# A change to a kernel

A Trainium2 kernel in raw Bass. Each change is traced through the code before it is run; then its result is given, and at the end why.

## The inputs

From the reference program:

~~~python
D_MODEL = 1024
BATCH = 1
SEQ = 256
DEPTH = 2
N_A_LAYERS = DEPTH // 2
N_B_LAYERS = DEPTH - N_A_LAYERS
D_SSM = D_MODEL
SSM_GROUP = 16
N_GROUPS = D_SSM // SSM_GROUP
STATE = 64
N_HEADS = 16
HEAD_DIM = 64
D_ATT = N_HEADS * HEAD_DIM
D_FF = 2816
CONV_W = 3
Q_BLOCK = 128
EPS = 1e-6
DT_MIN = 1e-3
DT_MAX = 1e-1
N_HEADS_A = 16
N_KV_A = 4
HEAD_DIM_A = 64
WINDOW = 128
N_HEADS_B = 8
KEY_DIM_B = 128
VAL_DIM_B = 128
CONV_K = 4
CHUNK = 64
NUM_BUCKETS = 32
MAX_DISTANCE = 128
DN_ALPHA = (2 * DEPTH) ** 0.25
DN_BETA = (8 * DEPTH) ** -0.25
LN_EPS = 1e-5
NORM_EPS = 1e-6
NEG_INF = -1e30
Q_A = N_HEADS_A * HEAD_DIM_A
KV_W = N_KV_A * HEAD_DIM_A
QK_B = N_HEADS_B * KEY_DIM_B
V_B = N_HEADS_B * VAL_DIM_B
CONV_CH = 2 * QK_B + V_B
SPLIT_SIZES = (Q_A, KV_W, KV_W, CONV_CH, N_HEADS_B, N_HEADS_B, V_B, 2 * D_MODEL)
N_IN = sum(SPLIT_SIZES)
SPLIT_POINTS = tuple(int(s) for s in np.cumsum(SPLIT_SIZES)[:-1])
_drawn_inputs = setup_inputs
def setup_inputs(seed=0):
    out = dict(first_inputs(seed))
    for name, value in second_inputs(seed + 1).items():
        if name != "x":
            out[name + "_2"] = value
    return out
def setup_inputs(seed=0):
    import zlib
    import numpy as np
    out = dict(_drawn_inputs(seed))
    spreads = {}
    factors = {'norm_mix': 5.139,
     'norm_ffn': 2.668,
     'norm_kv': 5.112,
     'norm_final': 2.723,
     'ssm_a_re': 8.0,
     'ssm_b_re': 3.231,
     'ssm_b_im': 3.204,
     'ssm_c_re': 3.255,
     'ssm_c_im': 3.207,
     'ffn_conv_b': 7.917,
     'dn_norm_g_2': 6.942,
     'sinks_2': 8.0,
     'rel_bias_2': 3.131}
    for name, (base, spread) in spreads.items():
        noise = np.random.default_rng([zlib.crc32(name.encode()), seed]).standard_normal(out[name].shape)
        drawn = base * np.exp(spread * noise) if base else spread * noise
        out[name] = __import__('jax').numpy.asarray(drawn.astype(out[name].dtype))
    for name, factor in factors.items():
        out[name] = (out[name] * factor).astype(out[name].dtype)
    return out
~~~

## The kernel

This version passes the check below. Parts that the changes do not touch are left out, as marked.

~~~python
import math
from contextlib import ExitStack
import numpy as np
import concourse.bass as bass
from concourse import mybir
F32 = mybir.dt.float32
F32R = mybir.dt.float32r
ALU = mybir.AluOpType
ACT = mybir.ActivationFunctionType
AX_X = mybir.AxisListType.X
P = 128
SEQ = 256
D = 1024
KT = D // P
# ... lines 15 to 23 left out
GROUPS, GH, ST = 64, 16, 64
PAIRS = GROUPS // 2
# ... lines 26 to 28 left out
RING = 4
HEADS, HD = 16, 64
# ... lines 31 to 39 left out
PK, PN = 4, 512
RAW, SPL = 2, 3
TRP = 4
# ... lines 43 to 51 left out
C_ID, C_LE, C_GE, C_GT, C_ONE = (i * P for i in range(5))
# ... lines 53 to 97 left out
def plan():
    panels, gemms = [], {}
# ... lines 100 to 107 left out
        gemms[name] = cols
# ... lines 109 to 143 left out
def build(nc, T, out):
    panels, gemms = plan()
    n_panels = len(panels)
    es = ExitStack()
    with es:
        def sb(name, shape, dt=F32, stack=es):
            return stack.enter_context(nc.sbuf_tensor(name, shape, dt))
        sems = {}
        def sem(name):
            if name not in sems:
                sems[name] = es.enter_context(nc.semaphore(name))
            return sems[name]
        raw = sb("raw", [P, RAW, PK, PN])
        w_hi = sb("w_hi", [P, SPL, PK, PN], F32R)
        w_lo = sb("w_lo", [P, SPL, PK, PN], F32R)
# ... lines 159 to 164 stand in the diff
        cst = sb("cst", [P, N_CONST])
        cols = sb("cols", [P, 6, 104])
        bdw_hi = sb("bdw_hi", [P, DEPTH, KT, 16], F32R)
        bdw_lo = sb("bdw_lo", [P, DEPTH, KT, 16], F32R)
# ... lines 169 to 177 left out
        ident = const(C_ID)
        xT_hi, xT_lo = xT[:, :, 0, :], xT[:, :, 1, :]
# ... lines 180 to 185 left out
        CT = sb("CT", [P, 2, PAIRS, GH], F32, s1)
        Kbd = sb("Kbd", [P, 2, Q, P], F32, s1)
        tmpv = sb("tmpv", [P, 2, 1024], F32, s1)
        Dsel = sb("Dsel", [P, 8, GH], F32, s1)
        s1c = ExitStack()
# ... lines 191 to 197 stand in the diff
        s1a.close()
        s1b = ExitStack()
        E = sb("E", [P, 2, PAIRS, 8, 8], F32, s1b)
        s1b.close()
        s1.close()
        stage = uT[:, 0:3, :].rearrange("p a (b c) -> p (a b) c", c=P)
        c_n = gb[:, :, :].rearrange("p r (f d s) -> p r f d s", f=8, d=2)
# ... lines 205 to 213 left out
        par = tb_flat[:, 0:12 * PAIRS].rearrange("p (q k) -> p q k", k=PAIRS)
        ftab = tb_flat[0:HEADS, 12 * PAIRS:12 * PAIRS + P]
# ... lines 216 to 283 left out
        acc = [es.enter_context(nc.psum_tensor(f"acc{i}", [P, 1024], F32)) for i in range(2)]
        turn_banks = [es.enter_context(nc.psum_tensor(f"trp{i}", [P, 1024], F32)) for i in range(2)]
        trp = [turn_banks[i // 2][:, 512 * (i % 2):512 * (i % 2) + 512] for i in range(TRP)]
        ftab_d = nc.dram_tensor("ftab_d", (HEADS, P, P), F32, kind="Internal").ap()
        raw_loaded = [sem(f"raw_loaded{i}") for i in range(RAW)]
        hi_ready, lo_ready, panel_used = sem("hi_ready"), sem("lo_ready"), sem("panel_used")
        acc_ready = sem("acc_ready")
        acc_freed = [sem("acc_freed0"), sem("acc_freed1")]
        use, filled = {}, {}
        n_use = n_fill = 0
        def uses(name, count, gemm=None):
            nonlocal n_use, n_fill
            use[name] = n_use
            for j in range(count):
                if gemm:
                    filled[n_use] = (panel_used, gemms[gemm][j][-1] + 1)
                else:
                    n_fill += 1
                    filled[n_use] = (acc_ready, n_fill)
                n_use += 1
# ... lines 304 to 306 left out
        def up_uses(name):
            nonlocal n_use
            use[name] = n_use
            for j, ps in enumerate(gemms[name]):
# ... lines 311 to 314 left out
                for _ in range(2 if j in MERGED else 1):
                    filled[n_use] = (panel_used, ps[-1] + 1)
                    n_use += 1
        def place(name, j):
# ... lines 319 to 329 stand in the diff
        up_uses("up0"), gemm_uses("down0")
        spots = {}
        def turn_spot(name, k):
            spots[name] = k, 1 + sum(at == k for at, _ in spots.values())
        gemm_uses("q"), gemm_uses("k")
        uses("z0", 1), turn_spot("z1", 0), turn_spot("z2", 1), uses("z3", 1)
# ... lines 336 to 368 left out
        def y_tiles(f, n=1):
            return A4(use["y"] + f // 4)[:, f % 4:f % 4 + n]
        def wait_filled(eng, u):
            eng.wait_ge(*filled[u])
        def freed(u):
            return acc_freed[u % 2], 1
        tsplits = {}
        def tsplit_no(name):
# ... lines 377 to 383 stand in the diff
                tsplit_no(f"{name}_{i}")
        norms = {n: i for i, n in enumerate(
            ["mix0", "ffn0", "mix1", "ffn1", "final"] + [f"ln{j}_{i}" for i in range(DEPTH) for j in range(3)])}
        naturals = {n: i for i, n in enumerate(["final"] + [f"ln{j}_{i}" for i in range(DEPTH) for j in range(3)])}
# ... lines 388 to 409 left out
        def A4(u, f=4):
            return acc[u % 2][:, :].rearrange("p (n t) -> p n t", n=f)
# ... lines 412 to 432 left out
        def bc(ap, axis, n):
            a = ap.unsqueeze(axis)
            shape = list(a.shape)
            shape[axis] = n
            return a.to_broadcast(shape)
# ... lines 438 to 445 left out
        def wait_evacuated(eng, u):
            eng.wait_ge(acc_freed[u % 2], u // 2 + 1)
# ... lines 448 to 453 left out
        def _(sp):
# ... lines 455 to 462 left out
            def output_map():
                for r, name in enumerate(("ssm_c_re", "ssm_c_im")):
                    for dup in range(2):
                        sp.dma_start(c_n[:, r, :, dup, :], T[name][0].rearrange("(f q) h p -> (q h) f p", q=8)).then_inc(sem("ssm_c_in"), 16)
# ... lines 467 to 473 left out
            for p, (w, index, k0, kt, (c0, c1)) in enumerate(panels):
# ... lines 475 to 485 left out
                if p >= RAW:
                    sp.wait_ge(lo_ready, p - RAW + 1)
# ... lines 488 to 491 left out
                if c1 == c0 + half:
                    sp.dma_start(slot, src[:, :, c0:c0 + PN]).then_inc(raw_loaded[p % RAW], 32)
                else:
                    sp.dma_start(slot[:, :, 0:half], src[:, :, c0:c0 + half]).then_inc(raw_loaded[p % RAW], 16)
                    sp.dma_start(slot[:, :, half:PN], src[:, :, c1:c1 + half]).then_inc(raw_loaded[p % RAW], 16)
# ... lines 497 to 502 left out
        def _(pool):
# ... lines 504 to 514 left out
            def inverse_root(name):
                for t in range(TT):
                    one = slice(t, t + 1)
# ... lines 518 to 523 stand in the diff
                if name == "final":
                    pool.dma_start(gb[:, 0, :], T["norm_final"].partition_broadcast(P)).then_inc(sem("gain_in"), 32)
                else:
# ... lines 527 to 529 left out
            def natural(name, before):
                n = naturals[name]
                pool.wait_ge(lo_ready, gemms[before][0][0] + SPL)
# ... lines 533 to 541 left out
                pool.sem_inc(sem("xnat_ready"), 1)
# ... lines 543 to 549 left out
            for i in range(DEPTH):
                inverse_root(f"ln0_{i}")
                natural(f"ln0_{i}", f"win{i}")
                for c in range(PORTIONS):
                    hs, n = slice(c * PORTION, (c + 1) * PORTION), PORTIONS * i + c
                    pool.wait_ge(lo_ready, gemms[f"win{i}"][0][0] + SPL + 2 + c)
# ... lines 556 to 559 left out
                    tt(biasL[:, hs, :], biasL[:, hs, :], bc(const(C_NEGU), 1, PORTION), ALU.add).then_inc(sem("bias_ready"), 1)
# ... lines 561 to 573 left out
        def _(act):
            step = Steps(act, "act_steps")
            A = nc.scalar.activation
            act.dma_start(ident, T["const_masks"][:, C_ID:C_ID + P]).then_inc(sem("ident_in"), 16)
# ... lines 578 to 584 left out
            def split_hi(p):
                if p >= n_panels:
                    return
                act.wait_ge(raw_loaded[p % RAW], 32 * (p // RAW + 1))
                if p >= SPL:
                    act.wait_ge(panel_used, p - SPL + 1)
                kt = panels[p][3]
                A(w_hi[:, p % SPL, 0:kt, :], raw[:, p % RAW, 0:kt, :], ACT.Copy).then_inc(hi_ready, 1)
# ... lines 593 to 601 left out
            def tsplit(name, gain=None, bias=None, groups=range(4), to=xT):
                to_hi = to[:, :, 0, :]
                for g in groups:
                    n = 4 * tsplits[name] + g
                    act.wait_ge(sem("turned"), n + 1)
                    tr = trp[n % TRP][:, :].rearrange("p (k t) -> p k t", k=2)
                    if gain is None:
                        A(to_hi[:, 2 * g:2 * g + 2, :], tr, ACT.Copy).then_inc(sem("xhi_ready"), 2)
                        continue
                    for k in range(2):
# ... lines 612 to 616 left out
                        ins.then_inc(sem("xhi_ready"), 1)
            def ffn(f):
                def gate(j, u):
# ... lines 620 to 623 left out
                    if j in MERGED:
                        act.wait_ge(panel_used, gemms[f"up{f}"][j][-1] + 1)
                        for half, v in enumerate(bank_parts(f"up{f}", j)):
                            A(folds[:, j % 2, 2 * half:2 * half + 2], v[:, :, 1], ACT.Copy).then_inc(sem("fold_copied"), 1)
# ... lines 628 to 640 left out
                def hidden(j, u):
# ... lines 642 to 645 left out
                    A(hT_hi[:, 2 * j:2 * j + 2, :], hbuf[:, (f * 11 + j) % 2], ACT.Copy).then_inc(sem("hhi_ready"), 1)
                gemm(f"up{f}", gate, hidden)
                gemm(f"down{f}", lambda j, u: None)
            u = use["par"]
            wait_filled(act, u)
            step(A(par[:, 0:2, :], acc[u % 2][:, 0:2 * PAIRS].rearrange("p (q k) -> p q k", q=2), ACT.Copy))
# ... lines 652 to 658 stand in the diff
                n = sum(q[1] for q in parts)
                ins = A(cols[:, i, 0:n], acc[u % 2][:, i * P:i * P + n], ACT.Copy)
                if i < 5:
                    step(ins)
# ... lines 663 to 684 stand in the diff
                    of = A4(u).rearrange("p f (c q j) -> p j f q c", c=8, q=8)
                    for at in range(Q):
                        ins = A(uT[:, 4 * j:4 * j + 4, at * NC_:at * NC_ + NC_].rearrange("p f (q c) -> p f q c", c=8), of[:, at], ACT.Copy)
# ... lines 688 to 692 left out
            def token_lags(half, ks):
                fs = slice(4 * half, 4 * half + 4)
                for k in ks:
                    for lag in range(Q):
# ... lines 697 to 732 stand in the diff
                    act.wait_ge(sem("Bm_ready"), 4)
# ... lines 734 to 740 stand in the diff
                driven(f)
                if f % 2:
                    turned_inputs(f + 3)
                    turned_inputs(f + 4)
            for f in range(4, 8):
                driven(f)
            split_hi(4)
            split_hi(5)
            act.wait_ge(sem("K_ready"), 4)
            A(lags.rearrange("p f l h -> p (f l h)"), trp[0][:, :], ACT.Copy).then_inc(sem("lags_ready"), 1)
            act.wait_ge(sem("masks_in"), 16)
            act.wait_ge(sem("lags_ready"), 1)
            def within(h):
# ... lines 754 to 757 left out
                for g in range(8):
                    A(Kbds[h % 2][:, :, :, g * GH:g * GH + GH], lags[:, 2 * h:2 * h + 2], ACT.Copy, scale=const(C_PAIR + g, 1)).then_inc(sem("Kbd_ready"), 1)
# ... lines 760 to 762 left out
            act.wait_ge(sem("ftab_stored"), 16)
            for q in range(4):
                act.wait_ge(sem("chunks_filled"), 4 * (q + 1))
                of = turn_banks[q % 2][:, :].rearrange("p (a n h) -> p a n h", a=2, h=GH)[:, :, 0:4 * Q]
                A(by_chunks[:, q].rearrange("p (n a h) -> p a n h", a=2, h=GH), of, ACT.Copy).then_inc(sem("chunks_copied"), 1)
# ... lines 768 to 777 left out
                A(xT_hi[:, 2 * q:2 * q + 2, :], y_gelu[q % 2], ACT.Copy).then_inc(sem("yhi_ready"), 1)
# ... lines 779 to 796 left out
            def queries(j, u):
                wait_filled(act, u)
                A(qT[:, 4 * j:4 * j + 4, :], A4(u), ACT.Copy, scale=HD ** -0.5).then_inc(*freed(u))
                if j == 0:
                    tsplit("kv", *gain_of("kv"))
            def keys_out(j, u):
                wait_filled(act, u)
                A(kT[:, 4 * j:4 * j + 4, :], A4(u), ACT.Copy).then_inc(*freed(u))
            def values_out(j):
                u = use[f"v{j}"]
                wait_filled(act, u)
                A(vn_[:, :, j * PN:(j + 1) * PN], A2(u), ACT.Copy).then_inc(*freed(u))
# ... lines 809 to 818 left out
            def weights(i):
                act.wait_ge(*spot_freed(f"rem{i}"))
                A(zS[:, 2 * i:2 * i + 2, :], zS[:, 2 * i:2 * i + 2, :], ACT.Exp).then_inc(sem("w_ready"), 1)
# ... lines 822 to 833 left out
            for j in range(2):
                u = use["oT"] + j
                wait_filled(act, u)
                A(xT_hi[:, 4 * j:4 * j + 4, :], A4(u), ACT.Copy).then_inc(sem("ohi_ready"), 1)
# ... lines 838 to 841 left out
            for i in range(DEPTH):
                ffn(2 + 2 * i)
                tsplit(f"ln0_{i}", *gain_of(f"ln0_{i}"))
                def win(j, u):
                    if j < CONV_COLS:
                        wait_filled(act, u)
                        for n in range(4):
                            c = 4 * j + n
                            A(qkT[:, c, :], A4(u)[:, n], ACT.Copy, scale=cols[:, 4 + i, 3 * CONV_T + c:3 * CONV_T + c + 1]).then_inc(sem("tap4_ready"), 1)
                    elif j < CONV_COLS + 2:
                        wait_filled(act, u)
                        c = 4 * (j - CONV_COLS)
                        A(qaT[:, c:c + 4, :], A4(u), ACT.Copy, scale=HD ** -0.5).then_inc(*freed(u))
                    else:
# ... lines 856 to 860 left out
                        A(va[:, :, :], acc[u % 2][:, 512:1024].rearrange("p (t n) -> p t n", t=TT), ACT.Copy).then_inc(*freed(u))
# ... lines 862 to 881 left out
                A(sm[:, 8], b[:, :, 0:8], ACT.Exp, scale=-1.0).then_inc(sem("beta_exp"), 1)
# ... lines 883 to 892 left out
                A(sums, trp[0][0:2 * DH, 0:SEQ], ACT.Ln, bias=cst[0:2 * DH, C_EPS:C_EPS + 1]).then_inc(sem("logs_ready"), 1)
# ... lines 894 to 1007 left out
        def _(dve):
# ... lines 1009 to 1013 left out
            def split_lo(p):
                if p >= n_panels:
                    return
                dve.wait_ge(hi_ready, p + 1)
                kt = panels[p][3]
                V_.tensor_tensor(w_lo[:, p % SPL, 0:kt, :], raw[:, p % RAW, 0:kt, :], w_hi[:, p % SPL, 0:kt, :].bitcast(F32),
                                 ALU.subtract).then_inc(lo_ready, 1)
# ... lines 1021 to 1067 left out
            def tsplit(name, gain=None, bias=None, groups=range(4), to=xT):
                to_hi, to_lo = to[:, :, 0, :], to[:, :, 1, :]
                for g in groups:
                    n = 4 * tsplits[name] + g
                    dve.wait_ge(sem("xhi_ready"), 2 * n + 2)
                    tr = trp[n % TRP][:, :].rearrange("p (k t) -> p k t", k=2)
                    ks = slice(2 * g, 2 * g + 2)
                    if gain is None:
                        V_.tensor_tensor(to_lo[:, ks, :], tr, to_hi[:, ks, :].bitcast(F32), ALU.subtract).then_inc(sem("xlo_ready"), 2)
# ... lines 1077 to 1083 left out
                    for k in range(2):
# ... lines 1085 to 1087 left out
                        V_.scalar_tensor_tensor(to_lo[:, kk, :], tr[:, k], gain[:, kk:kk + 1], leading[:, k],
                                                ALU.mult, ALU.subtract).then_inc(sem("xlo_ready"), 1)
            def add_to_x(name, to, eps, center=False, scale=None, nat=None):
                def add(u, j, ts):
                    xs = x[:, ts, j * PN:j * PN + PN]
# ... lines 1093 to 1122 left out
            def turned(name, to=xT):
# ... lines 1124 to 1127 left out
            def ffn(f, to, eps, center=False, scale=None, nat=None):
                def gate(j, u):
                    hn = f * 11 + j
                    h, (g, up) = hbuf[:, hn % 2], up_tiles(f, j)
                    if j in MERGED:
# ... lines 1133 to 1140 left out
                        else:
                            ins.then_inc(*freed(u + 1))
                            dve.wait_ge(sem("gate_folded"), n)
                            dve.sem_inc(*freed(u))
# ... lines 1145 to 1158 left out
                def hidden(j, u):
# ... lines 1160 to 1162 left out
                    V_.tensor_tensor(hT_lo[:, ts_, :], hbuf[:, hn % 2], hT_hi[:, ts_, :].bitcast(F32), ALU.subtract).then_inc(sem("hlo_ready"), 1)
# ... lines 1164 to 1166 left out
            def pr(i):
                return par[:, i, :]
            V_.memset(Bm[ST:P, :, :, :, 0:GH].rearrange("p r k l h -> p (r k l) h"), 0.0).then_inc(sem("Bm_cleared"), 1)
            for t in range(TT):
                dve.wait_ge(sem(f"x_in{t}"), 16)
                statistics(0, t, t + 1)
# ... lines 1173 to 1186 stand in the diff
            dve.sem_inc(sem("mag_in"), 1)
            do(ts(pr(6), pr(4), 1 / TWO_PI, MAGIC, ALU.mult, ALU.add))
            do(ts(pr(6), pr(6), -MAGIC, None, ALU.add))
            for part in two_pi_parts():
                do(stt(pr(4), pr(6), -part, pr(4), ALU.mult, ALU.add))
            do(ts(pr(4), pr(4), 3.1415925, -3.1415925, ALU.min, ALU.max))
            dve.sem_inc(sem("angle_ready"), 1)
# ... lines 1194 to 1201 stand in the diff
            def powers(to, of, n, by):
                t1, t2 = (tmpv[:, i, 0:n * 2 * PAIRS].rearrange("p (n r k) -> p n r k", n=n, r=2) for i in range(2))
                v = W[:, of:of + n]
                step(tt(t1, v[:, :, 0:3:2, :], bc(bc(W[:, by, 0, :], 1, 2), 1, n), ALU.mult))
                do(tt(t2, v[:, :, 2::-2, :], bc(W[:, by, 1:3, :], 1, n), ALU.mult))
                do(tt(W[:, to:to + n, 0:3:2, :], t1, t2, ALU.add))
                negated(to, to + n)
            dve.wait_ge(sem("trig_ready"), 3)
# ... lines 1210 to 1230 left out
            def input_rows(g):
                ks = slice(8 * g, 8 * g + 8)
# ... lines 1233 to 1237 left out
                for r in range(2):
                    for a in range(2):
                        rows = slice(a * ST, a * ST + ST)
                        step(tt(Bm[rows, r, ks, :, a * GH:a * GH + GH].rearrange("p k l h -> p l k h"), deep[0][rows, r], deep[1][rows, r], ALU.add))
                step.settle()
                dve.sem_inc(sem("Bm_ready"), 1)
# ... lines 1244 to 1252 stand in the diff
            powers(A16, A8_, 1, A8_)
            powers(A32, A16, 1, A16)
            dve.wait_ge(sem("masks_in"), 16)
            wait_evacuated(dve, use["cols"])
            tt(Dsel[:, :, :], bc(const(C_SAME, GH), 1, 8), bc(cols[:, 0, 40:48], 2, GH), ALU.mult).then_inc(sem("Dsel_ready"), 1)
# ... lines 1258 to 1278 left out
            for g in range(4):
                output_rows(g)
                dve.wait_ge(sem("bu_copied"), 2 * (g + 1))
                ks = slice(8 * g, 8 * g + 8)
                if g == 3:
                    dve.sem_inc(sem("CA_ready"), 1)
                advance(V1[:, :, ks], bq[:, :, ks, 0::2], bq[:, :, ks, 1::2], A4_, ks)
            advance(V2, V1[:, :, :, 0::2], V1[:, :, :, 1::2], A8_)
            advance(V3.unsqueeze(3), V2[:, :, :, 0:1], V2[:, :, :, 1:2], A16)
            def output_rest(q):
# ... lines 1289 to 1294 stand in the diff
            t1, t2 = (tmpv[:, i, 0:2 * PAIRS].rearrange("p (r k) -> p r k", r=2) for i in range(2))
            for c in range(2, 8):
                e = E[:, :, :, 0, c - 1]
                step(tt(t1, e, bc(W[:, A32, 0, :], 1, 2), ALU.mult))
# ... lines 1299 to 1304 left out
            for g in range(4):
                ks = slice(8 * g, 8 * g + 8)
                advance(E[:, :, ks, 1::2], E[:, :, ks, 0::2], bq[:, :, ks, 0::2], A4_, ks)
                dve.sem_inc(sem("E_ready"), 1)
# ... lines 1309 to 1315 left out
            def glu(j, u):
                h, xs = hbuf[:, j % 2], x[:, :, j * PN // 2:(j + 1) * PN // 2]
                if j < 3:
# ... lines 1319 to 1321 left out
                    V_.tensor_tensor(xs, xs, h, ALU.add).then_inc(sem("glu_added"), 1)
# ... lines 1323 to 1355 left out
            def remainders(i):
                dve.wait_ge(*spot_filled(f"rem{i}"))
                hs = slice(2 * i, 2 * i + 2)
                V_.tensor_tensor(zS[:, hs, :], zS[:, hs, :], spot_heads(f"rem{i}"), ALU.subtract).then_inc(spot_freed(f"rem{i}")[0], 1)
# ... lines 1360 to 1378 left out
            for j in range(2):
                u = use["oT"] + j
                dve.wait_ge(sem("ohi_ready"), j + 1)
                V_.tensor_tensor(xT_lo[:, 4 * j:4 * j + 4, :], A4(u), xT_hi[:, 4 * j:4 * j + 4, :].bitcast(F32), ALU.subtract).then_inc(*freed(u))
# ... lines 1383 to 1387 left out
            for i in range(DEPTH):
# ... lines 1389 to 1391 left out
                def short_conv(j, u):
                    if j == SIDE - 1:
                        t = use[f"bdT{i}"]
                        wait_filled(dve, t)
                        V_.tensor_copy(narrow, acc[t % 2][0:16, 0:SEQ]).then_inc(*freed(t))
# ... lines 1397 to 1416 left out
                V_.tensor_tensor(sm[:, 1], b[:, :, 8:16], bc(row[:, i, 1, :], 1, TT), ALU.add).then_inc(*freed(u))
                step(V_.tensor_scalar(nsnk[:, i], snk[:, i], -1.0, None, ALU.mult))
                wait_evacuated(dve, u)
                dve.sem_inc(sem("dt_raw"), 1)
# ... lines 1421 to 1424 left out
                V_.scalar_tensor_tensor(sm[:, 3], sm[:, 3], -1.0, bc(sm[:, 9, 0, :], 1, TT), ALU.mult, ALU.mult).then_inc(sem("g_ready"), 1)
                def scores(n):
# ... lines 1427 to 1441 left out
                    V_.tensor_tensor(r[2], bc(snk[:, i, hs], 2, 2), r[1], ALU.add).then_inc(sem("s_shifted"), 1)
# ... lines 1443 to 1621 left out
                for t in range(TT):
# ... lines 1623 to 1627 left out
                    V_.tensor_tensor(g, g, trp[2 + t][:, :], ALU.mult).then_inc(sem("a1_gated"), 1)
# ... lines 1629 to 1654 left out
        def _(pe):
            mm = nc.tensor.matmul
            def claim(u):
                if u >= 2:
                    pe.wait_ge(acc_freed[u % 2], u // 2)
                return acc[u % 2]
# ... lines 1661 to 1665 left out
            def features(name, j, u, src, n0=0, n1=4, arriving=None):
                out = A4(u)
                claim(u)
                for i, p in enumerate(gemms[name][j]):
                    pe.wait_ge(lo_ready, p + 1)
                    _, _, k0, kt, _ = panels[p]
                    if arriving and j == 0:
                        for k in range(kt):
                            arriving.leading(k0 + k)
                            for w in (w_hi, w_lo):
                                for n in range(4):
                                    mm(out[:, n], w[:, p % SPL, k, n * P:n * P + P], src[0][:, k0 + k, :], start=i == k == 0 and w is w_hi and n % 2 == 0,
                                       stop=False, skip_group_check=True)
                            if k % 2 == 0:
                                continue
                            for kk in (k - 1, k):
                                arriving.rest(k0 + kk)
                                for n in range(4):
                                    ins = mm(out[:, n], w_hi[:, p % SPL, kk, n * P:n * P + P], src[1][:, k0 + kk, :], start=False,
                                             stop=i == len(gemms[name][j]) - 1 and kk == kt - 1, skip_group_check=True)
                        ins.then_inc(panel_used, 1)
                        continue
                    for n in range(n0, n1):
                        for k in range(kt):
                            c = slice(n * P, n * P + P)
                            w = (w_hi[:, p % SPL, k, c], w_lo[:, p % SPL, k, c])
                            a = (src[0][:, k0 + k, :], src[1][:, k0 + k, :])
                            ins = product(out[:, n], (w, a), i == 0 and k == 0 and n % 2 == 0, i == len(gemms[name][j]) - 1 and k == kt - 1)
                    if n1 == 4:
                        ins.then_inc(panel_used, 1)
                    else:
                        values(name, j, u, src, p, i)
            def values(name, j, u, src, p, i):
# ... lines 1699 to 1706 left out
                ins.then_inc(panel_used, 1)
            def tokens(name, j, u, src, ready=None, arriving=None):
                out = A2(u)
                claim(u)
                for i, p in enumerate(gemms[name][j]):
                    pe.wait_ge(lo_ready, p + 1)
# ... lines 1713 to 1716 left out
                    if arriving and j == 0:
# ... lines 1718 to 1730 left out
                        ins.then_inc(panel_used, 1)
# ... lines 1732 to 1746 left out
                    ins.then_inc(panel_used, 1)
            def by_halves(ps, out, src):
                pe.wait_ge(lo_ready, ps[-1] + 1)
                for t in range(TT):
                    tok = slice(t * P, t * P + P)
                    for p in ps:
# ... lines 1753 to 1757 left out
                        if t:
                            ins.then_inc(panel_used, 1)
                    if t == 0:
                        ins.then_inc(sem("first_tokens"), 1)
            xs, hT = (xT_hi, xT_lo), (hT_hi, hT_lo)
            class Arriving:
                def __init__(self, name, between=None):
                    self.at, self.between = 8 * tsplits[name], between
                def leading(self, k):
                    pe.wait_ge(sem("xhi_ready"), self.at + k + 1)
                def rest(self, k):
                    pe.wait_ge(sem("xlo_ready"), self.at + k + 1)
# ... lines 1770 to 1772 left out
            def turn(name, src, groups=range(4)):
                for g in groups:
                    n = 4 * tsplits[name] + g
                    if n >= TRP:
                        pe.wait_ge(sem("xlo_ready"), 2 * (n - TRP + 1))
                    for k in range(2):
                        for t in range(TT):
                            ins = nc.tensor.transpose(trp[n % TRP][:, (2 * k + t) * P:(2 * k + t + 1) * P],
                                                      src[:, t, (2 * g + k) * P:(2 * g + k + 1) * P], ident)
# ... lines 1782 to 1788 stand in the diff
                    for g in range(4):
                        if t and g == 2:
                            pe.wait_ge(sem("xn_ready"), XN * norms[name] + XN)
# ... lines 1792 to 1798 stand in the diff
                    if turns.index((name, j)):
                        pe.wait_ge(sem("turn_freed"), turns.index((name, j)))
                else:
                    claim(u)
                    claim(u + 1)
                out = bank_parts(name, j)
                for i, p in enumerate(gemms[name][j]):
                    pe.wait_ge(lo_ready, p + 1)
# ... lines 1807 to 1813 left out
                    ins.then_inc(panel_used, 1)
# ... lines 1815 to 1828 left out
            for h in range(2):
                ins = mm(a[h * ST:h * ST + ST, 2 * PAIRS:3 * PAIRS], pn[:, 2, h:h + 1].to_broadcast([PAIRS, ST]), cst[0:PAIRS, C_ID:C_ID + PAIRS],
                         start=True, stop=True, skip_group_check=True)
            ins.then_inc(acc_ready, 1)
            pe.wait_ge(sem("cols_in"), 16 * sum(len(t) for t in COLUMN_TILES[:2]))
            pe.wait_ge(sem("conv_cols_in"), 16 * len(COLUMN_TILES[2:]))
            a = claim(use["cols"])
            for i, parts in enumerate(COLUMN_TILES):
# ... lines 1837 to 1879 stand in the diff
                        ins = mm(o[:, k, r], BT[:, f % RING, k, r, :], u_lags[:, 4 * f + k, :], start=k == r == 0, stop=True, skip_group_check=True)
                ins.then_inc(sem("bu_filled"), 1)
            def response(f):
                o = trp[0][:, :].rearrange("p (f l h) -> p f l h", f=8, l=Q)
                for lag in range(Q):
                    for r in range(2):
# ... lines 1886 to 1893 stand in the diff
                    turned_inputs(2 * g + 3)
                if g == 0:
# ... lines 1896 to 1908 left out
            wait_evacuated(pe, use["ssm_in0"])
            wait_evacuated(pe, use["ssm_in1"])
# ... lines 1911 to 1944 left out
            def gated_inputs(q):
# ... lines 1946 to 1948 left out
                pe.wait_ge(lo_ready, p + 1)
# ... lines 1950 to 1958 left out
                if q % 2:
                    ins.then_inc(panel_used, 1)
# ... lines 1961 to 2017 left out
            for j in range(2):
# ... lines 2019 to 2028 left out
                ins.then_inc(acc_ready, 1)
            for j in range(2):
                tokens("o", j, use["o"] + j, xs, lambda k0, kt: wait_evacuated(pe, use["oT"] + k0 // 4))
# ... lines 2032 to 2319 left out
~~~

## The check

Each version is built for the chip and then run in the instruction-level simulator with its race detector on. The run must end, and the outputs must be finite and agree with the reference within bounds. A version can fail by a data race, a semaphore race, a deadlock, NaN or inf, wrong values, a read of memory that it has not written, or a refusal by the build. The simulator fills memory that was never written with NaN and refuses most reads of bytes that still belong to an earlier tile. The race detector takes semaphore waits and drains, with what follows from them, as order. Queue order serves between TensorE's matmuls and transposes, except in the row-tile case below; on another engine it does not order a compute instruction's write after an earlier compute instruction's read, whatever the distance. It also counts as data races, when nothing orders them, two engines on one PSUM bank and 32-partition quadrant, reads included; two matmuls from different row tiles of one tiling mode into one bank and quadrant; and two Pool instructions in which different Q7 cores both read or both write the same 16 partitions, the cores being counted from each operand's start partition. A wait on an engine's compute instruction covers its earlier compute instructions. Most reads of SBUF or PSUM bytes last written under another tensor's name are refused, padding included.

## Change 1, to the kernel above

~~~diff
--- before.py
+++ after.py
@@ -159,6 +159,9 @@
         s0 = ExitStack()
         CA = sb("CA", [P, 4, Q, 2, P], F32, s0)
         s0.close()
+        s0a = ExitStack()
+        xf = sb("xf", [P, KT, SEQ], F32, s0a)
+        s0a.close()
         xT = sb("xT", [P, KT, 2, SEQ], F32R)
         x = sb("x", [P, TT, D])
         xn = sb("xn", [P, TT, D])
@@ -191,7 +194,6 @@
         bsel = sb("bsel", [BUCKETS, P], F32, s1c)
         relb = sb("relb", [BUCKETS, HEADS], F32, s1c)
         pn = sb("pn", [PAIRS, 3, P], F32, s1c)
-        xf = sb("xf", [P, KT, SEQ], F32, s1c)
         s1c.close()
         s1a = ExitStack()
         BT = sb("BT", [P, RING, 4, 2, P], F32, s1a)
@@ -319,11 +321,11 @@
             return pairs_at[name, j] if (name, j) in pairs_at else use[name] + j
         uses("par", 1)
         uses("cols", 1)
+        uses("ftab", 1)
         gemm_uses("ssm_in0")
         gemm_uses("ssm_in1")
-        uses("CT", 1)
-        uses("ftab", 1)
-        uses("BT", 8)
+        uses("CT", 2)
+        uses("BT", 6)
         use["y"] = n_use
         n_use += 2
         gemm_uses("glu")
@@ -377,7 +379,7 @@
             if name not in tsplits:
                 tsplits[name] = len(tsplits)
             return tsplits[name]
-        for name in ["mix0", "ffn0", "mix1", "kv", "ffn1", "final"]:
+        for name in ["ffn0", "mix1", "kv", "ffn1", "final"]:
             tsplit_no(name)
         for i in range(DEPTH):
             for name in ["ln0", "delta", "mixed", "ln1"] + ["ln2"] * (i < DEPTH - 1):
@@ -518,6 +520,9 @@
                     pool.wait_ge(sem("var_ready"), TT * norms[name] + t + 1)
                     tt(nrm[:, 3, one], nrm[:, 0, one], nrm[:, 1, one], ALU.pow).then_inc(sem("root_ready"), 1)
             inverse_root("mix0")
+            for p in range(4):
+                pool.wait_ge(panel_used, p + 1)
+                pool.sem_inc(lo_ready, 1)
             pool.wait_ge(sem("ftab_stored"), 16)
             order = list(naturals)
             def load_gain(name):
@@ -652,7 +657,7 @@
             A(par[:, 2, :], acc[u % 2][:, 2 * PAIRS:3 * PAIRS], ACT.Exp).then_inc(*freed(u))
             step.settle()
             act.sem_inc(sem("par_ready"), 1)
-            split_hi(0)
+            act.sem_inc(hi_ready, 4)
             u = use["cols"]
             wait_filled(act, u)
             for i, parts in enumerate(COLUMN_TILES):
@@ -663,22 +668,22 @@
             step.settle()
             ins.then_inc(*freed(u))
             wait_evacuated(act, u)
+            u = use["ftab"]
+            wait_filled(act, u)
+            A(ftab, acc[u % 2][0:HEADS, 0:P], ACT.Copy).then_inc(*freed(u))
+            wait_evacuated(act, u)
+            act.dma_start(ftab_d, bc(ftab, 1, P)).then_inc(sem("ftab_stored"), 16)
+            act.wait_ge(sem("mag_in"), 1)
+            A(par[:, 5, :], par[:, 3, :], ACT.Exp).then_inc(sem("trig_ready"), 1)
             gain, _ = gain_of("mix0")
             for g in range(4):
-                act.wait_ge(sem("turned"), 4 * tsplits["mix0"] + g + 1)
-                for k in range(2 * g, 2 * g + 2):
-                    A(xT_hi[:, k, :], trp[g][:, k % 2 * SEQ:(k % 2 + 1) * SEQ], ACT.Copy, scale=gain[:, k:k + 1]).then_inc(sem("xhi_ready"), 1)
+                act.wait_ge(sem("first_turned"), g + 1)
                 for k in range(2 * g, 2 * g + 2):
                     A(xf[:, k, :], trp[g][:, k % 2 * SEQ:(k % 2 + 1) * SEQ], ACT.Copy, scale=gain[:, k:k + 1]).then_inc(sem("xfull_ready"), 1)
                 if g == 1:
-                    split_hi(1)
-            act.wait_ge(sem("mag_in"), 1)
-            A(par[:, 5, :], par[:, 3, :], ACT.Exp).then_inc(sem("trig_ready"), 1)
-            act.wait_ge(sem("angle_ready"), 1)
-            A(par[:, 11, :], par[:, 4, :], ACT.Sin).then_inc(sem("trig_ready"), 1)
-            A(par[:, 6, :], par[:, 4, :], ACT.Sin, scale=0.5).then_inc(sem("trig_ready"), 1)
-            act.wait_ge(hi_ready, 2)
-            act.sem_inc(hi_ready, 2)
+                    act.wait_ge(sem("angle_ready"), 1)
+                    A(par[:, 11, :], par[:, 4, :], ACT.Sin).then_inc(sem("trig_ready"), 1)
+                    A(par[:, 6, :], par[:, 4, :], ACT.Sin, scale=0.5).then_inc(sem("trig_ready"), 1)
             def ssm_in(j):
                 def evacuate(_, u):
                     wait_filled(act, u)
@@ -697,36 +702,34 @@
                         to = u_lags[32 * lag:32 * lag + 32, 16 * half + k:16 * half + 16:4, :]
                         of = uT[32 * k:32 * k + 32, fs, (Q - 1 - lag) * NC_:(Q - lag) * NC_]
                         A(to, of, ACT.Copy).then_inc(sem("U_ready"), 1)
+            def turned_inputs(f):
+                if f < 2:
+                    act.wait_ge(sem("BT_turned"), f + 1)
+                    A(BT[:, f].rearrange("p k r m -> p (k r m)"), turn_banks[f][:, :], ACT.Copy).then_inc(sem("BT_copied"), 1)
+                    return
+                u = use["BT"] + f - 2
+                wait_filled(act, u)
+                if f >= RING:
+                    act.wait_ge(sem("bu_filled"), f - RING + 1)
+                A(BT[:, f % RING].rearrange("p k r m -> p (k r m)"), acc[u % 2][:, :], ACT.Copy).then_inc(*freed(u))
             ssm_in(0)(0, use["ssm_in0"])
             wait_evacuated(act, use["ssm_in0"])
             token_lags(0, range(4))
+            for f in range(2):
+                turned_inputs(f)
             ssm_in(1)(0, use["ssm_in1"])
             for r in range(2):
-                if r == 0:
-                    wait_filled(act, use["CT"])
-                else:
-                    act.wait_ge(sem("CT1_turned"), 1)
-                v = (turn_banks[1] if r else acc[use["CT"] % 2])[:, :].rearrange("p (f k a h) -> p f k a h", f=8, k=4, a=2)
+                u = use["CT"] + r
+                wait_filled(act, u)
+                v = acc[u % 2][:, :].rearrange("p (f k a h) -> p f k a h", f=8, k=4, a=2)
                 for a in range(2):
                     rows = slice(a * ST, a * ST + ST)
                     step(A(CT[rows, r].rearrange("p (f k) h -> p f k h", f=8), v[rows, :, :, a, :], ACT.Copy, scale=-1.0 if r else 1.0))
                 step.settle()
-                if r == 0:
-                    act.sem_inc(*freed(use["CT"]))
+                act.sem_inc(*freed(u))
             act.sem_inc(sem("CT_ready"), 1)
-            u = use["ftab"]
-            wait_filled(act, u)
-            A(ftab, acc[u % 2][0:HEADS, 0:P], ACT.Copy).then_inc(*freed(u))
-            wait_evacuated(act, u)
-            act.dma_start(ftab_d, bc(ftab, 1, P)).then_inc(sem("ftab_stored"), 16)
             act.wait_ge(sem("bdw_in"), 16)
             A(bdw_hi[:, :, :, :], bdw[:, :, :, :], ACT.Copy).then_inc(sem("bdw_hi_ready"), 1)
-            def turned_inputs(f):
-                u = use["BT"] + f
-                wait_filled(act, u)
-                if f >= RING:
-                    act.wait_ge(sem("bu_filled"), f - RING + 1)
-                A(BT[:, f % RING].rearrange("p k r m -> p (k r m)"), acc[u % 2][:, :], ACT.Copy).then_inc(*freed(u))
             def driven(f):
                 act.wait_ge(sem("bu_filled"), f + 1)
                 if f == 4:
@@ -734,7 +737,7 @@
                     act.wait_ge(sem("bdw_ready"), 1)
                 A(bu[:, :, 4 * f:4 * f + 4, :], trp[1 + f % 3][:, :].rearrange("p (k r c) -> p r k c", k=4, r=2), ACT.Copy).then_inc(sem("bu_copied"), 1)
             wait_evacuated(act, use["ssm_in1"])
-            for f in range(4):
+            for f in range(2, 4):
                 turned_inputs(f)
             for f in range(4):
                 token_lags(1, range(f, f + 1))
@@ -1173,14 +1176,6 @@
                 statistics(1, t, t + 1)
                 moments(t, EPS, False)
             norm("mix0")
-            split_lo(0)
-            def input_rests(groups):
-                for g in groups:
-                    ks = slice(2 * g, 2 * g + 2)
-                    dve.wait_ge(sem("xhi_ready"), 2 * g + 2)
-                    dve.wait_ge(sem("xfull_ready"), 2 * g + 2)
-                    V_.tensor_tensor(xT_lo[:, ks, :], xf[:, ks, :], xT_hi[:, ks, :].bitcast(F32), ALU.subtract).then_inc(sem("xlo_ready"), 2)
-            input_rests(range(2))
             dve.wait_ge(sem("par_ready"), 1)
             wait_evacuated(dve, use["par"])
             do(tt(par[:, 3:5, :], par[:, 0:2, :], bc(pr(2), 1, 2), ALU.mult))
@@ -1194,8 +1189,6 @@
             do(tt(par[:, 7:9, :], par[:, 0:2, :], par[:, 0:2, :], ALU.mult))
             do(tt(pr(9), pr(7), pr(8), ALU.add))
             step(V_.reciprocal(pr(9), pr(9)))
-            split_lo(1)
-            input_rests(range(2, 4))
             def negated(q0, q1):
                 w = W[:, q0:q1]
                 do(ts(w[:, :, 1:4:2, :], bc(w[:, :, 2, :], 2, 2), -1.0, None, ALU.mult))
@@ -1244,9 +1237,6 @@
             dve.wait_ge(sem("Bm_cleared"), 2)
             for g in range(4):
                 input_rows(g)
-            dve.wait_ge(panel_used, gemms["ssm_in1"][0][-1] + 1)
-            dve.wait_ge(lo_ready, 2)
-            dve.sem_inc(lo_ready, 2)
             dve.wait_ge(sem("bdw_hi_ready"), 1)
             V_.tensor_tensor(bdw_lo[:, :, :, :], bdw[:, :, :, :], bdw_hi[:, :, :, :].bitcast(F32), ALU.subtract).then_inc(sem("bdw_ready"), 1)
             powers(A8_, A4_, 1, A4_)
@@ -1289,6 +1279,7 @@
                 dve.wait_ge(sem("yhi_ready"), q + 1)
                 ks = slice(2 * q, 2 * q + 2)
                 V_.tensor_tensor(xT_lo[:, ks, :], y_gelu[q % 2], xT_hi[:, ks, :].bitcast(F32), ALU.subtract).then_inc(sem("ylo_ready"), 1)
+            dve.wait_ge(lo_ready, 4)
             split_lo(4)
             step(V_.memset(E[:, :, :, 0, 0], 0.0))
             do(V_.tensor_copy(E[:, :, :, 0, 1], V3[:, :, :, 0]))
@@ -1782,7 +1773,8 @@
                     ins.then_inc(sem("turned"), 1)
             def turn_norm(name):
                 if name != "mix0":
-                    pe.wait_ge(sem("xlo_ready"), 8 * tsplits[name])
+                    if tsplits[name]:
+                        pe.wait_ge(sem("xlo_ready"), 8 * tsplits[name])
                     stay_warm(trp[3], 2)
                 for t in range(TT):
                     pe.wait_ge(sem("xn_ready"), XN * norms[name] + t + 1)
@@ -1792,7 +1784,7 @@
                         for k in range(2):
                             ins = nc.tensor.transpose(trp[g][:, (2 * k + t) * P:(2 * k + t + 1) * P], xn[:, t, (2 * g + k) * P:(2 * g + k + 1) * P], ident)
                         if t:
-                            ins.then_inc(sem("turned"), 1)
+                            ins.then_inc(sem("first_turned" if name == "mix0" else "turned"), 1)
             def merged(name, j):
                 u = place(name, j)
                 if u is None:
@@ -1837,43 +1829,42 @@
                 n = sum(q[1] for q in parts)
                 ins = nc.tensor.transpose(a[:, i * P:i * P + n], stage[0:n, i, :], cst[0:n, C_ID:C_ID + n])
             ins.then_inc(acc_ready, 1)
-            turn_norm("mix0")
-            features("ssm_in0", 0, use["ssm_in0"], xs, arriving=Arriving("mix0"))
-            out = A4(use["ssm_in1"])
-            claim(use["ssm_in1"])
-            pe.wait_ge(sem("xfull_ready"), KT)
-            for p in gemms["ssm_in1"][0]:
-                pe.wait_ge(raw_loaded[p % RAW], 32 * (p // RAW + 1))
-                _, _, k0, kt, _ = panels[p]
-                for n in range(4):
-                    for k in range(kt):
-                        ins = mm(out[:, n], raw[:, p % RAW, k, n * P:n * P + P], xf[:, k0 + k, :], start=k0 + k == 0 and n % 2 == 0,
-                                 stop=k0 + k == KT - 1, skip_group_check=True)
-                ins.then_inc(panel_used, 1)
-            pe.wait_ge(sem("ssm_c_in"), 64)
-            for r in range(2):
-                a = turn_banks[1] if r else claim(use["CT"])
-                for f in range(8):
-                    ins = nc.tensor.transpose(a[:, f * P:f * P + P], c_n[:, r, f].rearrange("p a b -> p (a b)"), ident)
-                ins.then_inc(*((sem("CT1_turned"), 1) if r else (acc_ready, 1)))
             pe.wait_ge(sem("buckets_in"), 32)
             a = claim(use["ftab"])
             mm(a[0:HEADS, 0:P], relb[:, :], bsel[:, :], start=True, stop=True).then_inc(acc_ready, 1)
+            turn_norm("mix0")
+            def inputs(name, between=None):
+                out = A4(use[name])
+                claim(use[name])
+                for p in gemms[name][0]:
+                    pe.wait_ge(raw_loaded[p % RAW], 32 * (p // RAW + 1))
+                    _, _, k0, kt, _ = panels[p]
+                    for k in range(kt):
+                        pe.wait_ge(sem("xfull_ready"), k0 + k + 1)
+                        for n in range(4):
+                            ins = mm(out[:, n], raw[:, p % RAW, k, n * P:n * P + P], xf[:, k0 + k, :], start=k0 + k == 0 and n % 2 == 0,
+                                     stop=k0 + k == KT - 1, skip_group_check=True)
+                    ins.then_inc(panel_used, 1)
+                    if between and k0 == 0:
+                        between()
             def turned_inputs(f):
-                a = claim(use["BT"] + f)
+                a = turn_banks[f] if f < 2 else claim(use["BT"] + f - 2)
                 if f % 2 == 0:
                     pe.wait_ge(sem("Bm_ready"), f // 2 + 1)
                 for k in range(4):
                     for r in range(2):
                         at = (2 * k + r) * P
                         ins = nc.tensor.transpose(a[:, at:at + P], Bm[:, r, 4 * f + k].rearrange("p l c -> p (l c)"), ident)
-                ins.then_inc(acc_ready, 1)
+                ins.then_inc(*((sem("BT_turned"), 1) if f < 2 else (acc_ready, 1)))
             def driven(f):
                 if f >= 3:
                     pe.wait_ge(sem("bu_copied"), f - 2)
                 if f % 4 == 0:
                     pe.wait_ge(sem("U_ready"), 16 * (f // 4 + 1))
-                wait_evacuated(pe, use["BT"] + f)
+                if f < 2:
+                    pe.wait_ge(sem("BT_copied"), f + 1)
+                else:
+                    wait_evacuated(pe, use["BT"] + f - 2)
                 o = trp[1 + f % 3][:, :].rearrange("p (k r c) -> p k r c", k=4, r=2)
                 for k in range(4):
                     for r in range(2):
@@ -1886,8 +1877,17 @@
                         for k in range(4):
                             rows, pair = slice(32 * k, 32 * k + 32), 4 * f + k
                             mm(o[rows, f, lag, :], Bm[:, r, pair, lag, :], CT[:, r, pair, :], start=lag == f == r == 0, stop=r == 1, skip_group_check=True)
-            turned_inputs(0)
-            turned_inputs(1)
+            def two_turned():
+                turned_inputs(0)
+                turned_inputs(1)
+            inputs("ssm_in0")
+            inputs("ssm_in1", two_turned)
+            pe.wait_ge(sem("ssm_c_in"), 64)
+            for r in range(2):
+                a = claim(use["CT"] + r)
+                for f in range(8):
+                    ins = nc.tensor.transpose(a[:, f * P:f * P + P], c_n[:, r, f].rearrange("p a b -> p (a b)"), ident)
+                ins.then_inc(acc_ready, 1)
             for g in range(4):
                 if g < 3:
                     turned_inputs(2 * g + 2)
~~~

### Trace

1. Hunks in diff order.
 - `xf` [128,8,256] F32 moves from stack `s1c` to `s0a`, over the bytes of `CA` and the first half of `xT`.
 - Uses are renumbered: `ftab` earlier, `CT` two, `BT` six.
 - `mix0` leaves `tsplits`.
 - Pool gains four waits on `panel_used`, each followed by a `lo_ready` increment.
 - ACT: `split_hi(0)` and `split_hi(1)` give way to `sem_inc(hi_ready, 4)`. The `ftab` evacuation and store move ahead of the `xf` copies, the `xT_hi` writes go, the Sin steps move, and `BT` 0 and 1 come from `turn_banks`.
 - DVE loses `split_lo(0)`, `split_lo(1)`, `input_rests` and the `panel_used`/`lo_ready` pair. It gains `wait_ge(lo_ready, 4)`.
 - PE: `turn_norm` uses `first_turned`. The `ftab` matmul comes first, both input gemms run in fp32 from `raw`, `BT` 0 and 1 are turned between panels, and `CT` comes last.

2. Accumulator slots. The uses are now par 0, cols 1, ftab 2, ssm_in0 3, ssm_in1 4, CT 5 and 6, BT 7 to 12, y 13 and 14. `claim(2)` needs `acc_freed0 >= 1` (par). `claim(3)` needs `acc_freed1 >= 1` (cols). `claim(4)` needs `acc_freed0 >= 2` (ftab), `claim(5)` `acc_freed1 >= 2` (ssm_in0), and `claim(6)` `acc_freed0 >= 3` (ssm_in1). BT 7 needs `acc_freed1 >= 3` (first CT), and the ACT loop gives `sem_inc(*freed(u))` for each r. The `acc_ready` numbers are par 1, cols 2, ftab 3, CT 4 and 5, BT 6 to 11. PE issues in that order, because `turned_inputs(0)` and `(1)` use `BT_turned` instead. The numbering agrees.

3. Panels. ssm_in0 is p 0 and 1, ssm_in1 is p 2 and 3. SP reloads slot 0 for p 2 at `lo_ready >= 1`, and Pool gives that after `panel_used >= 1`. For p 4 it needs 3, given after `panel_used >= 3`. `hi_ready` starts at 4 and `split_hi(4)` makes it 5, as `split_lo(4)` expects. Could the DVE increment on `lo_ready` mix with Pool's? `dve.wait_ge(lo_ready, 4)` stands before `split_lo(4)`, so Pool's four come first. No semaphore race here.

4. `xf` under `CA` and `xT`. `xf` takes 8·256·4 = 8192 bytes and `xT` 16384, so it fits under `xT`. The removed DVE wait on `panel_used` used to order later `CA` writes after the matmuls. Does anything replace it? `dve.wait_ge(sem("bdw_hi_ready"), 1)` comes before `output_rows`. ACT's `bdw_hi` copy follows `wait_filled` on both CT uses, and PE increments those after every matmul that reads `xf`. MATMULs complete in program order by the Trainium skill's TensorE page. That closes the `CA` question. The next `xT_hi` write, in the `yhi` steps, is later still.

5. `trp` banks. ACT copies `trp[g]` to `xf`, giving `xfull_ready` 2, 4, 6, 8. `inputs` waits `k0 + k + 1`, reaching 8 at the end of ssm_in0, so the BT turns in `turn_banks` meet no ACT reader. `driven(0)` writes `trp[1]` after `BT_copied >= 1`, and `driven(1)` writes `trp[2]` after 2. `BT` slots 0 and 1 lie over `bsel`, `relb` and `pn`, whose PE reads precede `BT_turned`. Clean.

6. Deadlock. PE between p 2 and p 3 waits `Bm_ready >= 1`. DVE needs `trig_ready >= 3`, and ACT gives the Sins after `first_turned` 2 and `angle_ready`. DVE reaches `angle_ready` from `par_ready` and its own norm. ACT waits `mag_in` before the turned banks, and DVE gives that without the banks. ACT waits `BT_turned` before evacuating ssm_in1, which the second half of ssm_in1 does not need. No cycle is printed. The source of `buckets_in` and of the second `Bm_cleared` is in left-out lines.

7. Turn numbers. `ffn0` becomes tsplit 0, so `turned`, `xhi_ready` and `xlo_ready` all count from zero. The mix0 transposes increment `first_turned` and no longer touch `turned`. The guarded `if tsplits[name]` skips a wait for 0. Consistent.

8. What hung on the old place of `ftab`? `ftab_stored` is waited for by Pool just before `order = list(naturals)` and `load_gain`. `load_gain("final")` issues `pool.dma_start(gb[:, 0, :], ...)`, with no wait printed in that branch. `c_n = gb[:, :, :].rearrange(...)` is the same tensor: `c_n[:, 0]` is `gb[:, 0, :]`. SP fills it with `ssm_c_re`, and PE reads it as `c_n[:, r, f]` in the CT transposes.
 Before the change PE did the CT transposes, then the `ftab` matmul with its `acc_ready`. ACT waited for that, copied and stored, so `ftab_stored >= 16` meant that every `c_n` read was over.

9. After the change the `ftab` matmul is issued before `turn_norm("mix0")`, and ACT stores the table before the first `xf` copy. `ftab_stored` now says nothing about CT. Does the new Pool loop cover it? Its last wait is `panel_used >= 4`, given by the last matmul of `inputs("ssm_in1", two_turned)`. PE then waits `ssm_c_in >= 64`, and only then transposes `c_n`. So Pool's two waits can both be met with all sixteen transposes outstanding, and even with SP's fill of `c_n` outstanding.
 A gain load there writes the 4 KiB per partition of `gb[:, 0, :]` while PE reads `c_n[:, 0, f]`, f = 0 to 7, with no semaphore between them. It also competes with SP's DMA into the same bytes. The Trainium skill's DMA page states that two DMAs are ordered only through a completion semaphore.

10. Limit of step 9: the line that first calls `load_gain` is left out, so a further wait before that call cannot be excluded. `natural("final", ...)` is the first user of that gain, and the shown wait stands directly before the function.

11. Weighing. Slots, panels, `xf` aliasing, banks and turn counts hold. The one broken order is between the CT reads of `c_n` and the first gain load into `gb`, which `ftab_stored` used to give. The race detector would see it whatever the timing. The forecast is a data race on `gb`, with the hidden call as the remaining doubt.

Verdict before the run: it fails with a data race (chance of passing: 32 in 100).

### Result

The version passed the check. It also gave the right result on a Trainium2 chip.

## Why change 1 passed

A near version failed with a semaphore race:

~~~text
SemaphoreRace: DVE (I-3783) increments semaphore 103:lo_ready from 4 to 5 and is not ordered after SP (I-79)'s wait for it >= 4, which can be met by Pool (I-870) (incremented it to 4) and also by this update: on hardware the wait may pass after either.
~~~

From that version to this one:

~~~diff
--- before.py
+++ after.py
@@ -1280,4 +1280,5 @@
                 ks = slice(2 * q, 2 * q + 2)
                 V_.tensor_tensor(xT_lo[:, ks, :], y_gelu[q % 2], xT_hi[:, ks, :].bitcast(F32), ALU.subtract).then_inc(sem("ylo_ready"), 1)
+            dve.wait_ge(lo_ready, 4)
             split_lo(4)
             step(V_.memset(E[:, :, :, 0, 0], 0.0))
~~~

The fragile place is `lo_ready`, which two engines now raise. Pool gives values 1 to 4 (`pool.wait_ge(panel_used, p + 1)`, then `pool.sem_inc(lo_ready, 1)`), and DVE's `split_lo(4)` gives the fifth. SP waits `sp.wait_ge(lo_ready, p - RAW + 1)`: 3 for p = 4 and 4 for p = 5.

`dve.wait_ge(lo_ready, 4)` stands just before `split_lo(4)`. DVE can therefore increment only once Pool's fourth increment has met SP's wait for 4.

The near version lacks only that line. Its message names DVE's increment "from 4 to 5", SP's "wait for it >= 4" and Pool's update to 4. The rule is that an increment which another engine's wait does not count, but which could meet it, must be ordered after that wait or after the increments that the wait counts.

A second delicate place is `BT`. ACT copies slots 0 and 1 while PE may still read `xf` for panel 3. The `s1c` tensors before `xf` fill 512 + 64 + 1536 = 2112 bytes, so in its old place `xf` would have lain under those 4 KiB slots (this combination not run). Moving `xf` to `s0a` removes that overlap.

The order between the `c_n` reads and the gain load into `gb` rests on lines left out; the run reports no race there.

The trace in hindsight. Step 9 went wrong. It assumed that the gain load may run directly after `pool.wait_ge(sem("ftab_stored"), 16)`, although `def load_gain(name):` only defines a function; a definition's place says nothing about when its DMA issues. The printed lines show the lost `ftab_stored` order but no call, so they supported a question, not a race. Step 10 said as much, and step 11 still ranked the race first. The passing version does not have this race as far as the detector shows.

Step 3 was right about `dve.wait_ge(lo_ready, 4)`, but stopped at p = 4 and never named the exposed wait, p = 5 for 4.

Step 5 put `bsel`, `relb` and `pn` under `BT` slots 0 and 1. Their 2112 bytes fit within slot 0's 4096. Step 4 checked `xf` against `CA` and `xT`, but no step asked why `xf` left `s1c`, where the early `BT` copies would have met it.

To carry over. When a change lets a second engine raise a semaphore that a third waits on, check each later increment by the other engine for a wait that orders it after the increments which the third's wait counts, or after the third's wait itself. A DMA inside a helper's definition should be placed by its call before it is called a race.
